# A change to a kernel

A Trainium2 kernel in raw Bass. Each change is traced through the code before it is run; then its result is given, and at the end why.

## The inputs

From the reference program:

~~~python
D_MODEL = 1024
BATCH = 1
SEQ = 256
DEPTH = 2
GRID_W = 64
CTX_LEN = 256
Q_BLOCK = 128
ROPE_BASE = 10000.0
EPS = 1e-6
MLA_HEADS = 8
MLA_NOPE = 64
MLA_ROPE = 32
MLA_QK = MLA_NOPE + MLA_ROPE
MLA_V = 64
MLA_Q_RANK = 384
MLA_KV_RANK = 256
GQA_HEADS = 8
GQA_KV_HEADS = 2
GQA_GROUP = GQA_HEADS // GQA_KV_HEADS
GQA_DIM = 64
FOUR_GROUPS = 4
FOUR_GROUP_DIM = 128
FOUR_WIDTH = FOUR_GROUPS * FOUR_GROUP_DIM
D_FF = 2816
CONV_W = 3
N_BRANCH = 3
KV_COLS = MLA_KV_RANK + MLA_ROPE + 2 * GQA_KV_HEADS * GQA_DIM
Q_COLS = MLA_Q_RANK + GQA_HEADS * GQA_DIM
FOUR_START = KV_COLS + Q_COLS
GATE_START = FOUR_START + FOUR_WIDTH
IN_COLS = GATE_START + N_BRANCH * D_MODEL
A_HEADS = 8
A_HEAD_DIM = 64
A_WIDTH = A_HEADS * A_HEAD_DIM
DILATED_PATTERNS = ((128, 1), (512, 4), (2048, 16))
A_HALF_STEPS = 64
A_BLOCK = 64
REL_BUCKETS = 32
REL_MAX_DISTANCE = 1024
B_HEADS = 4
B_KEY_DIM = 128
B_VAL_DIM = 256
B_K_WIDTH = B_HEADS * B_KEY_DIM
B_V_WIDTH = B_HEADS * B_VAL_DIM
CHUNK = 32
def setup_inputs(seed=0):
    out = dict(first_inputs(seed))
    for name, value in second_inputs(seed + 1).items():
        if name != "x":
            out[name + "_2"] = value
    return out
def setup_inputs(seed=0):
    import zlib
    import numpy as np
    out = dict(_drawn_inputs(seed))
    spreads = {}
    factors = {'ctx': 2.968,
     'b_mod': 3.808,
     'g_norm1': 8.0,
     'g_norm2': 6.056,
     'g_cq': 8.0,
     'g_ckv': 8.0,
     'g_qn_mla': 8.0,
     'g_kn_mla': 8.0,
     'g_qn_gqa': 8.0,
     'g_kn_gqa': 8.0,
     'conv_b': 8.0,
     'gla_gate_up_2': 2.674,
     'gla_gate_bias_2': 7.741,
     'gla_norm_2': 28.764,
     'hgrn_lower_bounds_2': 8.0,
     'hgrn_norm_2': 25.542,
     'rel_bias_2': 8.0}
    for name, (base, spread) in spreads.items():
        noise = np.random.default_rng([zlib.crc32(name.encode()), seed]).standard_normal(out[name].shape)
        drawn = base * np.exp(spread * noise) if base else spread * noise
        out[name] = __import__('jax').numpy.asarray(drawn.astype(out[name].dtype))
    for name, factor in factors.items():
        out[name] = (out[name] * factor).astype(out[name].dtype)
    return out
~~~

## The kernel

This version passes the check below. Parts that the changes do not touch are left out, as marked.

~~~python
from contextlib import ExitStack
import concourse.bass as bass
import numpy as np
from concourse import mybir
F32 = mybir.dt.float32
F32R = mybir.dt.float32r
U32 = mybir.dt.uint32
ALU = mybir.AluOpType
ACT = mybir.ActivationFunctionType
AX = mybir.AxisListType
P = 128
D = 1024
# ... lines 13 to 20 left out
GQA_KV, GQA_DIM = 2, 64
# ... lines 22 to 27 left out
D_FF = 2816
KF = D_FF // P
# ... lines 30 to 49 left out
BUCKETS = 32
# ... lines 51 to 57 left out
WIDE = 512
# ... lines 59 to 74 left out
X_UPDATES = 24
# ... lines 76 to 147 left out
def two_block_kernel(nc, a, out):
    ctx = ExitStack()
    with ctx:
# ... lines 151 to 155 left out
        x_tok = sb("x_tok", [P, 4, D])
# ... lines 157 to 166 left out
        small = sb("small", [P, 96])
# ... lines 168 to 170 left out
        SIZES = (RING * SLOT, 2 * PAIRS * SLOT, 2 * KD * 512, 24576)
        RAW, SPLIT, ACTS, X = (sum(SIZES[:i]) for i in range(4))
        WORK = sum(SIZES)
        arena_at = -(-nc.sbuf_base // 32) * 32
        regions = [(at, sb(f"region{i}", [P, n])) for i, (at, n) in enumerate(zip((RAW, SPLIT, ACTS, X), SIZES))]
# ... lines 176 to 184 left out
        def view(at, *shape):
            return shaped(rows(P, at, int(np.prod(shape))), shape)
# ... lines 187 to 194 left out
        hT = parts("normed", ACTS, KD, 512)
# ... lines 196 to 201 left out
        first_w = [view(at, CHUNK8) for at in [RAW + s * SLOT for s in range(RING)] + [SPLIT + s * SLOT for s in range(2 * PAIRS)]
                   + [ACTS + s * CHUNK8 for s in range(FIRST_MOD - RING - 2 * PAIRS)]]
# ... lines 204 to 215 left out
        lat_squares = view(X, 2560)
        w_ukv_sb = view(X + 16000, 2, 1024)
        proj = view(X + 8192, 4, AT_GATE)
        latkv = view(X + 20096, 2, 512)
        pr, prT = view(X + 18048, 2, 512), view(X + 19072, 2, 512)
        lat_n = view(X + 18048, 2, D)
        o_sb = view(X + 20096, D)
        rope_p = view(X + 19328, 2, HEADS * ROPE)
        squared = [view(X + 21120, 768), view(X + 18816, 512)]
        turned_gqa_in = view(X + 21888, 512)
        raw = [view(X + 22400, 768), view(X + 18048, 768)]
        rope_t = view(X + 23168, 2, 512)
        dft_l = view(X + 16000, 2, 512)
        gate_rows = rows(2 * KD, X + 17024, 512)
        foT = parts("fourier_out", X + 20096, 4, 512)
        yT = parts("merged", X + 8192, KD, 512)
        sg = view(X + 16384, 3, 512)
        tmp = view(X + 17920, 2, 512)
        y_sum = view(X + 18944, 2, 512)
        mT = view(X, KF, 512)
        mT_parts = (rounded("ffn_mid_coarse", X + KF * 512, KF, 512), rounded("ffn_mid_fine", X, KF, 512))
        conv_a, conv_v = view(X + 2 * KF * 512, 2, 512), view(X + 2 * KF * 512 + 1024, 2, 512)
        gate_b = [view(X + 18432, 2, D), view(ACTS, 2, D)]
        piece = [view(X + 16384, 2, WIDE), view(ACTS + 2 * D, 2, WIDE)]
        lnb = x_tok[:, 2:4, :]
        xT = parts("x_turned", ACTS, KD, SEQ)
        sgT = view(ACTS + 4096, KM, SEQ)
        resets = view(ACTS + 7168, 512)
        ones = view(ACTS + 7680, P)
        tri = nc.alloc_sbuf_tensor_at("tri", [P, 2, P], U32, offset=arena_at + 4 * (ACTS + 7840))
        y2T = parts("mixed", X, KM, SEQ)
        decay = [[view(X + 6144 + (6 * d + j) * 512, 512) for j in range(6)] for d in range(2)]
        sT = view(X + 12288, 2, 2 * GROUP, P)
        totals, spans = [[view(X + 13312 + (2 * e + d) * 2 * GROUP * CHUNKS, 2, GROUP * CHUNKS) for d in range(2)]
                         for e in range(2)]
        osb = view(X + 15360, D)
        osq = view(X + 16384, D)
        rsd = view(X + 17408, 512)
        qbT, kbT = view(X + 17920, 4, SEQ), view(X + 18944, 4, SEQ)
        vb = view(X + 19968, 2, D)
        gate_ab = view(X + 22016, 2, 4, SEQ)
        lrT = rows(2 * GATE_RANK, X + 24064, SEQ)
        up_sb = shaped(rows(2 * GATE_RANK, X + 16384, 2 * 512), (2, 512))
        zt = view(X + 1024, D)
        biasH = view(X + 6144, 2, HEADS, SEQ)
        qaT, kaT = view(X + 10240, 4, SEQ), view(X + 11264, 4, SEQ)
# ... lines 262 to 275 left out
        gemm_done = sem("gemm_done")
# ... lines 277 to 282 left out
        x_done = sem("x_done")
        zeros_ready, gains_ready, tables_ready, gqa_ready = sem("zeros_ready"), sem("gains_ready"), sem("tables_ready"), sem("gqa_ready")
        roots_ready, xn_ready = sem("roots_ready"), sem("xn_ready")
        h_coarse, h_ready, act_coarse = sem("h_coarse"), sem("h_ready"), sem("act_coarse")
# ... lines 287 to 293 left out
        tri_loaded, ln_loaded, ln_root = sem("tri_loaded"), sem("ln_loaded"), sem("ln_root")
# ... lines 295 to 300 left out
        out_saved = sem("out_saved")
# ... lines 302 to 309 left out
        def _(pe):
# ... lines 311 to 426 left out
            def xn_transposes(t):
                seen_next(xn_ready)
                for half in range(2):
                    transposes([xn[:, t % 2, k * P:(k + 1) * P] for k in range(4 * half, 4 * half + 4)])
# ... lines 431 to 488 left out
            def heads_prep(l):
                tiles = prep_tiles(l)
                def products(kind, t):
# ... lines 492 to 494 left out
                    for half in range(2):
                        if kind == "k":
                            latent_product(latkv, t, w_ukv_sb, 2, 512, 512 * half)
                        else:
                            latent_product(latq, t, w_uq_sb, 3, 384, 384 * half)
# ... lines 500 to 513 left out
            def attend(l):
# ... lines 515 to 527 left out
                def after(i):
                    if i % 16 == 15:
                        evacuated()
                        for half in range(2):
                            transposes([o_sb[:, k * P:(k + 1) * P] for k in range(4 * half, 4 * half + 4)])
# ... lines 533 to 641 left out
            def ffn_down(l):
# ... lines 643 to 661 left out
                seen[m_done].next(KF)
# ... lines 663 to 674 left out
            first_transposes(1)
            first_product(5)
            first_product(6)
            first_transposes(2)
            xn_transposes(0)
            first_product(7)
            first_transposes(3)
            for l in range(DEPTH):
                norm(4, project=True, started=int(l == 0))
                project(l)
                latents(l)
                heads_prep(l)
                attend(l)
                if l == 0:
                    mod_chunk(last=True)
                    gate_transposes()
                fourier(l)
                merge(l)
                mix_out(l)
# ... lines 694 to 703 stand in the diff
                w = split_weights(KD, COLS)
                for j in range(2):
                    feature_product(w, KD, j * P, xT, SEQ)
            def tokens():
                w = split_weights(KD, COLS)
                for t in range(2):
                    token_product(xT, t, w, COLS)
            def scan_scores(d):
                e_run, e_q, e_last, e_k, span2, span3 = decay[d]
                older, newer = (0, 1) if d == 0 else (1, 0)
                tiles = [(h, t) for t in range(2) for h in range(GROUP)]
                seen_next(qe_ready)
                ps = begin()
                for j, (h, t) in enumerate(tiles):
                    c = h * SEQ + t * P
                    nc.tensor.matmul(ps[:, j * P:(j + 1) * P], e_k[:, c:c + P], e_q[:, c:c + P], start=True, stop=True,
                                     skip_group_check=True)
                seen_next(kd_ready)
                seen_next(qd_ready)
# ... lines 723 to 752 left out
                                                  sT[:, int(src != t), src * GROUP + h, :], start=(src == 0), stop=(src == 1),
                                                  skip_group_check=True)
                mm.then_inc(scan_read, 1)
            def scan_norm(V):
                seen_next(o_sq)
                ps = begin()
                nv = V // P
                for h in range(GROUP):
                    for vh in range(nv):
                        un = h * nv + vh
                        mm = nc.tensor.matmul(ps[:, h * SEQ:(h + 1) * SEQ], ones, osq[:, un * SEQ:(un + 1) * SEQ],
                                              start=(vh == 0), stop=(vh == nv - 1))
                end(mm)
            held = pb[4:6]
            def out_part(part, accs):
                w = split_weights(WIDE_ROWS, WIDE)
                for t in range(2):
                    mm = token_rows(accs[t][:, :], y2T, WIDE_ROWS * part, t, w, WIDE_ROWS, WIDE, part == 0, part == OUT_PARTS - 1)
                    if part == OUT_PARTS - 1:
# ... lines 772 to 778 stand in the diff
                features()
            for _ in range(2):
                tokens()
            pe.wait_ge(up_loaded, 32)
            for d in range(2):
                for h in range(B_HEADS):
                    ps = begin()
                    end(nc.tensor.matmul(ps[:, 0:SEQ], up_sb[:, d, h * P:(h + 1) * P], lrT, start=True, stop=True))
            for _ in range(2):
                features()
            evacuated()
            filled = [0]
            def fill():
                features() if filled[0] < 4 else tokens()
                filled[0] += 1
            def turned_out(i):
                if i % HEADS == HEADS - 1:
                    evacuated()
                    transposes([oa[:, i // HEADS, k * P:(k + 1) * P] for k in range(4)])
# ... lines 798 to 802 left out
            for _ in range(2):
                features()
            for grp in range(2):
                for d in range(2):
                    scored = scan_scores(d)
                    if grp == 0:
                        features()
                    elif d == 0:
                        seen_next(y_ready, 2)
                        out_part(0, held)
                if grp:
                    scan_norm(B_VAL)
                scan_out(B_VAL, vb[:, :, grp * 512:(grp + 1) * 512], pb[6:8], scored)
            rest = [begin() for _ in range(2)]
            out_part(0, rest)
            scan_norm(B_VAL)
            seen_next(y_ready)
            out_part(1, held)
            out_part(1, rest)
# ... lines 822 to 828 stand in the diff
            for _ in range(3):
                features()
            for g in range(C_GROUPS):
                v = c_in[g % 2][:, C_V, :].rearrange("p (t n) -> p t n", t=2)
                more, gates = g + 1 < C_GROUPS, g + 2 < C_GROUPS
                for d in range(2):
                    scored = scan_scores(d)
                if more:
                    features()
                else:
                    seen_next(y_ready, 2)
                    out_part(0, held)
                scan_out(C_DIM, v, [pb[6 + g % 2]], scored)
                if not more:
                    rest = [begin() for _ in range(2)]
                    out_part(0, rest)
                if more:
                    tokens()
                    features()
# ... lines 848 to 858 left out
        def _(act):
# ... lines 860 to 863 left out
            seen = {s: Tally(s) for s in (x_done, h_ready, raw_ready, ssh_ready, max_done, pT_done, mid_ready, lng_ready,
                                          f_ready, d_ready, scan_read, ln_root, y_ready)}
# ... lines 866 to 869 left out
            act.dma_start(x_tok[:, 0:2, :], a["x"][0].rearrange("(t p) d -> p t d", p=P)).then_inc(x_loaded, 16)
# ... lines 871 to 880 left out
            def step(ins):
                ins.then_inc(act_done, 1)
                done.next()
# ... lines 884 to 913 left out
            def sqrt_table():
                step(nc.scalar.activation(small[:, 94:95], eps[:, 0:1], ACT.Sqrt))
            def squares_of_x(tiles, updates=None):
                for t in tiles:
                    if updates:
                        act.wait_ge(x_done, updates - len(tiles) + t + 1)
                    step(nc.scalar.activation(squares[:, t * D:(t + 1) * D], x_tok[:, t, :], ACT.Square, accum_out=small[:, t:t + 1]))
            def roots_of_x(t0, t1):
                nc.scalar.activation(small[:, 4 + t0:4 + t1], small[:, t0:t1], ACT.Sqrt, scale=1.0 / D,
                                     bias=eps[:, 0:1]).then_inc(roots_ready, 1)
            def norm(l, second, nt, updates):
                if updates:
                    sqrt_table()
                    squares_of_x(range(nt), updates)
# ... lines 928 to 978 left out
            def latent_roots(l):
# ... lines 980 to 982 left out
                for t in range(4):
                    step(nc.scalar.activation(lat_squares[:, t * KV_RANK:(t + 1) * KV_RANK], proj[:, t, AT_CKV:AT_CKV + KV_RANK],
                                              ACT.Square, accum_out=small[:, 16 + t:17 + t]))
                    if t < full:
                        at = 4 * KV_RANK + t * Q_RANK
                        step(nc.scalar.activation(lat_squares[:, at:at + Q_RANK], proj[:, t, AT_CQ:AT_CQ + Q_RANK], ACT.Square,
                                                  accum_out=small[:, 20 + t:21 + t]))
                settle()
                nc.scalar.activation(small[:, 24:28], small[:, 16:20], ACT.Sqrt, scale=1.0 / KV_RANK,
                                     bias=eps[:, 0:1]).then_inc(roots_ready, 1)
                nc.scalar.activation(small[:, 28:28 + full], small[:, 20:20 + full], ACT.Sqrt, scale=1.0 / Q_RANK,
# ... lines 994 to 1018 left out
            def heads_prep(l):
                tiles = prep_tiles(l)
                def raw_of(s):
                    kind, t = tiles[s]
                    dst = raw[s % 2]
                    if kind == "q":
                        for half in range(2):
                            b, ps = take()
                            read(nc.scalar.copy(dst[:, half * 384:(half + 1) * 384], ps[:, 0:384]), b)
# ... lines 1028 to 1030 left out
                    for half in range(2):
                        b, ps = take()
                        kv = ps[:, :].rearrange("p (h d) -> p h d", h=4)
                        step(nc.scalar.copy(rv[:, 4 * half:4 * half + 4, 0:NOPE], kv[:, :, 0:NOPE]))
                        at = AT_CQ if half else AT_CKV
# ... lines 1036 to 1045 left out
                def roots_of(kind):
                    seen_next(ssh_ready)
                    for which in range(2):
                        heads, d = (GQA_HEADS_OF[kind], GQA_DIM) if which else (HEADS, MLA_QK)
                        scale, e = (1.0 / d, 0) if kind == "k" else (1.0, 1 + which)
                        m = nc.scalar.activation(small[:, 16 + 8 * which:16 + 8 * which + heads],
                                                 small[:, 8 * which:8 * which + heads],
# ... lines 1053 to 1064 left out
                def turned_gqa(kind, t):
# ... lines 1066 to 1071 left out
                    if kind == "k":
                        read(copy(kT[:, HEADS, t * P:(t + 1) * P], ps[:, 0:P], slice(0, P)), b)
                    else:
                        per = HEADS // GQA_KV
                        for g in range(GQA_KV):
                            rows_of = slice(g * GQA_DIM, (g + 1) * GQA_DIM)
# ... lines 1078 to 1093 left out
            def attend(l):
                def after(i):
                    if i % 16 == 15:
                        for half in range(2):
                            coarse_of(oT[0][:, i // 16, 4 * half:4 * half + 4, :])
                heads_loop(16 * items_of(l), pr, prT, lambda i: 512 if i < 32 else 256, None, mod_chunk,
                           MOD_FILLS if l == 0 else (), after, True)
            def heads_loop(heads, p_sb, pT_sb, keys_of, s_in, fill, fills, after, scaled=False):
                made = []
                for i in range(heads + 2):
                    if i < heads:
# ... lines 1105 to 1111 left out
                        nc.scalar.activation(p_sb[:, J % 2, 0:nk], src, ACT.Exp, bias=small[:, at + J % 4:at + 1 + J % 4],
                                             scale=q_scale[:, i // 16, i % 16:i % 16 + 1] if scaled else 1.0,
                                             accum_out=small[:, 52 + J % 4:53 + J % 4]).then_inc(exp_done, 1)
# ... lines 1115 to 1162 left out
            def ffn_up(l):
# ... lines 1164 to 1171 left out
                def pair(f, used):
# ... lines 1173 to 1179 left out
                    for j in range(2):
                        middle(conv_v, j, f + j + KF)
# ... lines 1182 to 1192 left out
                seen[mid_ready].next(KF)
# ... lines 1194 to 1223 left out
            updates = 0
            for l in range(DEPTH):
                norm(l, 0, 4, updates)
# ... lines 1227 to 1238 left out
                updates += D // WIDE * items_of(l)
                norm(l, 1, items_of(l), updates)
                ffn_up(l)
                ffn_down(l)
                updates += D // WIDE * items_of(l)
                seen[y_ready].next(KD)
            def turn_x():
                for t in range(2):
                    for half in range(2):
                        coarse_of(xT[0][:, 4 * half:4 * half + 4, t * P:(t + 1) * P])
# ... lines 1249 to 1297 left out
            def out_tail(following):
# ... lines 1299 to 1307 left out
                for t in range(2):
                    u.event()
                    seen_next(ln_root)
                    nc.scalar.activation(small[:, 80 + t:81 + t], small[:, 73 + 2 * t:74 + 2 * t], ACT.Sqrt,
                                         bias=eps[:, 3:4]).then_inc(roots_ready, 1)
            turn_x()
# ... lines 1314 to 1369 left out
            turn_x()
# ... lines 1371 to 1420 left out
        def _(dve):
# ... lines 1422 to 1438 left out
            def step(ins):
                ins.then_inc(dve_done, 1)
                done.next()
            def settle():
                dve.wait_ge(dve_done, done.now())
            def link(ins):
                step(ins)
                settle()
# ... lines 1447 to 1455 left out
            def fine(size):
# ... lines 1457 to 1459 left out
                nc.vector.tensor_tensor(w_fi[:, p, 0:size], raw_w[:, s, 0:size], w_co[:, p, 0:size].bitcast(F32),
                                        ALU.subtract).then_inc(fine_ready, 1)
            def fine_of(acts, k0, k, t0, t):
                b, ps = take()
                seen_next(act_coarse)
                read(nc.vector.tensor_tensor(acts[1][:, k0:k0 + k, t0:t0 + t],
                                             ps[:, 0:k * t].rearrange("p (k t) -> p k t", k=k),
                                             acts[0][:, k0:k0 + k, t0:t0 + t].bitcast(F32), ALU.subtract), b)
            def split_here(parts, src):
                link(nc.vector.tensor_copy(parts[0], src))
                return nc.vector.tensor_tensor(parts[1], src, parts[0].bitcast(F32), ALU.subtract)
# ... lines 1471 to 1476 left out
            def mod_out(unit, l, c, n):
                b, ps = made(unit)
                at = slice(2 * c, 2 * (c + n))
# ... lines 1480 to 1482 left out
                link(nc.vector.tensor_reduce(mod_t[:, l, at, :], strips, AX.X, ALU.add))
                read(nc.vector.tensor_tensor(mod_t[:, l, at, :], mod_t[:, l, at, :], bias, ALU.add), b)
# ... lines 1485 to 1498 left out
            def gains(l, second):
                sec, g = (4, T_G2) if second else (1, T_G1)
                gain = cols[:, 2 * l, g:g + KD].rearrange("p (k s) -> p k s", s=1).to_broadcast([P, KD, 2])
                return nc.vector.scalar_tensor_tensor(out=mod_gain[:, l, second, :, :], in0=mod_t[:, l, sec * KD:(sec + 1) * KD, :],
                                                      scalar=1.0, in1=gain, op0=ALU.add, op1=ALU.mult)
            def xn_of(t):
                nc.vector.tensor_scalar(xn[:, t % 2, :], x_tok[:, t, :], small[:, 8 + t:9 + t], None, ALU.mult).then_inc(xn_ready, 1)
            def norm_begin(t0, t1):
                seen_next(roots_ready)
                link(nc.vector.reciprocal(small[:, 8 + t0:8 + t1], small[:, 4 + t0:4 + t1]))
# ... lines 1509 to 1525 left out
            def norm_out(l, t, second, used, unit=None):
# ... lines 1527 to 1534 left out
                for k in range(4, 8):
                    m = nc.vector.tensor_scalar(affine[:, t % 2, k, :], ps[:, (k - 4) * P:(k - 3) * P],
                                                mod_gain[:, l, second, k, t // 2:t // 2 + 1],
                                                mod_t[:, l, 3 * KD * second + k, t // 2:t // 2 + 1], ALU.mult, ALU.add)
# ... lines 1539 to 1543 left out
                at = slice(t * P, (t + 1) * P)
                link(nc.vector.tensor_copy(hT[0][:, 4:8, at], affine[:, t % 2, 4:8, :]))
                seen_next(h_coarse)
                nc.vector.tensor_tensor(hT[1][:, :, at], affine[:, t % 2, :, :], hT[0][:, :, at].bitcast(F32),
                                        ALU.subtract).then_inc(h_ready, 1)
# ... lines 1549 to 1565 left out
            def latent_begin(l):
# ... lines 1567 to 1569 left out
                step(nc.vector.reciprocal(small[:, 56:60], small[:, 24:28]))
                link(nc.vector.reciprocal(small[:, 60:60 + full], small[:, 28:28 + full]))
                for t in range(2):
                    latent_rows(l, t)
            def latent_rows(l, t):
                m = nc.vector.tensor_scalar(lat_n[:, t % 2, 0:KV_RANK], proj[:, t, AT_CKV:AT_CKV + KV_RANK],
                                            small[:, 56 + t:57 + t], None, ALU.mult)
                if t < items_of(l):
                    step(m)
                    m = nc.vector.tensor_scalar(lat_n[:, t % 2, KV_RANK:KV_RANK + Q_RANK], proj[:, t, AT_CQ:AT_CQ + Q_RANK],
                                                small[:, 60 + t:61 + t], None, ALU.mult)
                m.then_inc(xn_ready, 1)
            def latents(l):
                full = items_of(l)
                used = []
                def turned(t):
                    skip()
                    if t < full:
                        b, ps = take()
                        for k in range(3):
                            m = nc.vector.tensor_scalar(latq[:, k, t * P:(t + 1) * P], ps[:, k * P:(k + 1) * P],
                                                        cols[:, 2 * l, T_CQ + k:T_CQ + k + 1], None, ALU.mult)
# ... lines 1592 to 1604 left out
            def heads_prep(l):
                tiles = prep_tiles(l)
                def sums_of(kind):
                    for which in range(2):
                        heads, d = (GQA_HEADS_OF[kind], GQA_DIM) if which else (HEADS, MLA_QK)
                        seen_next(sq_ready)
                        m = nc.vector.tensor_reduce(small[:, 8 * which:8 * which + heads],
                                                    squared[which][:, 0:heads * d].rearrange("p (h d) -> p h d", h=heads),
                                                    AX.X, ALU.add)
# ... lines 1614 to 1617 left out
                def rotate(dst, src, table, heads, half):
                    ra, rb = [rope_p[:, j].rearrange("p (h f e) -> p h f e", h=heads, f=2) for j in range(2)]
                    for part, factor in ((ra, 0), (rb, 1)):
                        by = table[:, factor:factor + 1, :].rearrange("p o (f e) -> p o f e", f=2).to_broadcast([P, heads, 2, half])
                        step(nc.vector.tensor_tensor(part, src, by, ALU.mult))
                    settle()
                    step(nc.vector.tensor_tensor(dst(0), ra[:, :, 0, :], rb[:, :, 1, :], ALU.subtract))
                    return nc.vector.tensor_tensor(dst(1), ra[:, :, 1, :], rb[:, :, 0, :], ALU.add)
# ... lines 1626 to 1629 left out
                def rotate_gqa(s):
# ... lines 1631 to 1634 left out
                    half = GQA_DIM // 2
                    table = rope_gqa[:, int(kind == "k"), 2 * t:2 * t + 2, :]
                    ra, rb = [rope_t[:, j, 0:heads * GQA_DIM].rearrange("p (h f e) -> p h f e", h=heads, f=2) for j in range(2)]
                    for part, factor in ((ra, 0), (rb, 1)):
                        by = table[:, factor:factor + 1, :].rearrange("p o (f e) -> p o f e", f=2).to_broadcast([P, heads, 2, half])
                        step(nc.vector.tensor_tensor(part, src, by, ALU.mult))
                    settle()
                    ov = out.rearrange("p (a g f e) -> p f g a e", g=GQA_KV, f=2, e=half)
                    av, bv = [v.rearrange("p (g a) f e -> p f g a e", g=GQA_KV) for v in (ra, rb)]
                    step(nc.vector.tensor_tensor(ov[:, 0], av[:, 0], bv[:, 1], ALU.subtract))
                    return nc.vector.tensor_tensor(ov[:, 1], av[:, 1], bv[:, 0], ALU.add)
# ... lines 1646 to 1652 left out
                for s, (kind, t) in enumerate(tiles):
# ... lines 1654 to 1679 left out
                    if kind == "q":
                        step(nc.vector.reciprocal(q_scale[:, t, :], small[:, 16:32]))
                    else:
                        link(nc.vector.reciprocal(small[:, 64:74], small[:, 16:26]))
                        heads = raw[s % 2].rearrange("p (h d) -> p h d", h=HEADS)
                        nc.vector.tensor_tensor(heads, heads, over_heads(small[:, 64:72], HEADS, MLA_QK), ALU.mult).then_inc(nrm_ready, 1)
                        keys = turned_gqa_in[:, 0:GQA_KV * GQA_DIM].rearrange("p (h d) -> p h d", h=GQA_KV)
                        src = keys if roped else proj[:, t, AT_KG:AT_KG + GQA_KV * GQA_DIM].rearrange("p (h d) -> p h d", h=GQA_KV)
                        nc.vector.tensor_tensor(keys, src, over_heads(small[:, 72:74], GQA_KV, GQA_DIM), ALU.mult).then_inc(gqa_ready, 1)
# ... lines 1689 to 1692 left out
            def attend(l):
                def after(i):
                    if i % 16 == 15:
                        for half in range(2):
                            fine_of([v[:, i // 16] for v in oT], 4 * half, 4, 0, P)
                heads_loop(16 * items_of(l), lambda i: 512 if i < 32 else 256, lambda i: o_sb[:, i % 16 * 64:i % 16 * 64 + 64], None,
                           mod_chunk, MOD_FILLS if l == 0 else (), after, True)
            def heads_loop(heads, keys_of, dst, bias, fill, fills, after, scaled=False):
                for i in range(heads + 3):
                    if i < heads:
# ... lines 1703 to 1706 left out
                        if bias is not None:
                            if i >= 2:
                                dve.wait_ge(exp_done, J - 2)
                            nc.vector.scalar_tensor_tensor(out=s_sb[:, J % 2, :], in0=src, scalar=A_DIM ** -0.5, in1=bias(i),
                                                           op0=ALU.mult, op1=ALU.add).then_inc(biased, 1)
# ... lines 1712 to 1714 left out
                        largest = nc.vector.tensor_reduce(small[:, 48 + J % 4:49 + J % 4], src, AX.X, ALU.max, negate=True)
                        if scaled:
                            link(largest)
                            largest = nc.vector.tensor_tensor(small[:, 88 + J % 4:89 + J % 4], small[:, 48 + J % 4:49 + J % 4],
                                                              q_scale[:, i // 16, i % 16:i % 16 + 1], ALU.mult)
                        largest.then_inc(max_done, 1)
                    if i >= 3:
                        b, ps = take()
                        J = n_max[0] - 3 if i < heads else n_max[0] - (heads + 2 - i)
                        link(nc.vector.reciprocal(small[:, 84 + J % 4:85 + J % 4], small[:, 52 + J % 4:53 + J % 4]))
                        read(nc.vector.tensor_scalar(dst(i - 3), ps[:, 0:64],
                                                     small[:, 84 + J % 4:85 + J % 4], None, ALU.mult), b)
# ... lines 1727 to 1737 left out
            def merge(l):
                n = items_of(l) * P
                with dve.Fori(0, KD // 2) as i:
# ... lines 1741 to 1743 left out
                    for f in range(2):
# ... lines 1745 to 1753 left out
                        for br in range(3):
# ... lines 1755 to 1757 left out
                            read(nc.vector.tensor_tensor(dst, sg[:, br, 0:n], ps[:, 0:n], ALU.mult), b)
                            dve.wait_ge(bank_read[b], u.reads_now(b))
                            if br:
                                link(nc.vector.tensor_tensor(y, y, dst, ALU.add))
# ... lines 1762 to 1766 left out
            def add_to_x(use, t, c, s, b, ps, k):
                gates, pieces = gate_b[use], piece[use]
                read(nc.vector.tensor_tensor(pieces[:, k % 2, :], ps[:, 0:WIDE], gates[:, s, bass.ds(c, WIDE)], ALU.mult), b)
                dve.wait_ge(bank_read[b], u.reads_now(b))
                xs = x_tok[:, t, bass.ds(c, WIDE)]
                nc.vector.tensor_tensor(xs, xs, pieces[:, k % 2, :], ALU.add).then_inc(x_done, 1)
# ... lines 1773 to 1783 left out
            def ffn_up(l):
                ns = items_of(l) // 2
                n = items_of(l) * P
                def taps(f, acc, j):
# ... lines 1788 to 1791 left out
                    link(nc.vector.scalar_tensor_tensor(out=a_s[:, :, 1:SEQ], in0=u_s[:, :, 0:SEQ - 1],
                                                        scalar=cols[:, 2 * l, bass.ds(f + T_TAP0, 1)],
                                                        in1=a_s[:, :, 1:SEQ], op0=ALU.mult, op1=ALU.add))
                    read(nc.vector.scalar_tensor_tensor(out=a_s[:, :, 0:SEQ - 1], in0=u_s[:, :, 1:SEQ],
                                                        scalar=cols[:, 2 * l + 1, bass.ds(f + T_TAP2, 1)],
                                                        in1=a_s[:, :, 0:SEQ - 1], op0=ALU.mult, op1=ALU.add), b)
                    return b
                def pair(f):
# ... lines 1800 to 1803 left out
                    for j in range(2):
                        b = taps(f + j + KF, conv_v, j)
                        dve.wait_ge(bank_read[b], u.reads_now(b))
                        seen_next(silu_done)
                        nc.vector.tensor_tensor(mT[:, bass.ds(f + j, 1), 0:n], conv_a[:, j, 0:n], conv_v[:, j, 0:n],
                                                ALU.mult).then_inc(mid_ready, 1)
# ... lines 1810 to 1845 left out
            nc.vector.memset(small[:, 95:96], 0.0).then_inc(mid_ready, 1)
# ... lines 1847 to 1863 left out
            read(nc.vector.tensor_tensor(diff_sb, ps[0:HEADS, 0:DIFFS], lncount_sb, ALU.add), b)
            dve.wait_ge(bank_read[b], u.reads_now(b))
            nc.vector.memset(small[:, 95:96], 0.0).then_inc(diff_ready, 1)
# ... lines 1867 to 1880 left out
            for l in range(DEPTH):
# ... lines 1882 to 1899 left out
                dve.wait_ge(x_done, n_x[0])
# ... lines 1901 to 1903 left out
                dve.wait_ge(x_done, n_x[0])
            assert n_x[0] == X_UPDATES
            nc.vector.memset(up_sb, 0.0).then_inc(up_cleared, 1)
            step(nc.vector.memset(ones, 1.0))
            link(nc.vector.memset(resets, 1.0))
            step(nc.vector.memset(resets.rearrange("p (c t) -> p c t", t=CHUNK)[:, :, 0:1], 0.0))
            def turn_x():
                for t in range(2):
                    for half in range(2):
                        fine_of(xT, 4 * half, 4, t * P, P)
# ... lines 1914 to 1917 left out
            def decays(d, g):
                run, mid, last = decay[d][0:3]
                scans[0] += 1
                if d == 0:
                    link(nc.vector.tensor_tensor_scan(run, resets, g, 0.0, ALU.mult, ALU.add))
                else:
                    link(nc.vector.tensor_tensor_scan(run[:, ::-1], resets, g[:, ::-1], 0.0, ALU.mult, ALU.add))
# ... lines 1925 to 1927 left out
                nc.vector.tensor_tensor(lv, rv[:, :, end:end + 1].to_broadcast(shape), rv, ALU.subtract).then_inc(d_ready, 1)
                nc.vector.tensor_tensor(mv, rv, rv[:, :, ref:ref + 1].to_broadcast(shape), ALU.subtract).then_inc(d_ready, 1)
# ... lines 1930 to 1932 left out
                step(nc.vector.tensor_tensor(far[:, :, 1:7:5], total[:, :, 2:6:3], total[:, :, 3:5], ALU.add))
# ... lines 1934 to 1937 left out
                nc.vector.tensor_tensor(far[:, :, 0:8:7], far[:, :, 1:7:5], total[:, :, 1:7:5], ALU.add).then_inc(d_ready, 1)
            def factors(d, scan, q, k):
                run, mid, last, inv, span2, span3 = decay[d]
                dve.wait_ge(exps_ready, 5 * scan + 4)
                nc.vector.tensor_tensor(last, last, k, ALU.mult).then_inc(kd_ready, 1)
                step(nc.vector.tensor_tensor(mid, mid, q, ALU.mult))
                nc.vector.tensor_tensor(inv, inv, k, ALU.mult).then_inc(qe_ready, 1)
                dve.wait_ge(exps_ready, 5 * scan + 5)
                nc.vector.tensor_tensor(run, run, q, ALU.mult).then_inc(qd_ready, 1)
                near = spans[d][:, 0, :].rearrange("p (a c) -> p a c", c=4)
                far = spans[d][:, 1, :].rearrange("p (h c) -> p h c", h=GROUP)
                for src, half in ((last, d), (run, 1 - d)):
                    seen_next(kd_ready if src is last else qd_ready)
                    o, i = [v.rearrange("p (a c t) -> p a c t", c=4, t=CHUNK)[:, :, 2 * half:2 * half + 2, :] for v in (span2, src)]
                    by = near[:, :, 2 * half:2 * half + 2].rearrange("p a (c o) -> p a c o", o=1).to_broadcast([P, 2 * GROUP, 2, CHUNK])
                    m = nc.vector.tensor_tensor(o, i, by, ALU.mult)
# ... lines 1954 to 1956 left out
                for src, t in ((last, d), (run, 1 - d)):
                    o, i = [v.rearrange("p (h c t) -> p h c t", h=GROUP, t=CHUNK)[:, :, 4 * t:4 * t + 4, :] for v in (span3, src)]
                    by = far[:, :, 4 * t:4 * t + 4].rearrange("p h (c o) -> p h c o", o=1).to_broadcast([P, GROUP, 4, CHUNK])
                    m = nc.vector.tensor_tensor(o, i, by, ALU.mult)
# ... lines 1961 to 1976 left out
            def norm_roots(root):
                dve.wait_ge(bank_read[root[0]], root[1])
                link(nc.vector.reciprocal(rsd, rsd))
            def scan_norm(V, f0, gain0, gates):
# ... lines 1981 to 1984 left out
                for vh in range(nv):
                    step(nc.vector.tensor_tensor(ov[:, :, vh, :], ov[:, :, vh, :], rb, ALU.mult))
                settle()
                for un in range(units):
                    o = osb[:, un * SEQ:(un + 1) * SEQ]
                    step(nc.vector.scalar_tensor_tensor(out=o, in0=o, scalar=cols[:, 4, gain0 + un:gain0 + un + 1],
                                                        in1=gates[:, un, :], op0=ALU.mult, op1=ALU.mult))
# ... lines 1992 to 1998 left out
            def out_rows(t, c, ps):
                xs = x_tok[:, t, c * WIDE:(c + 1) * WIDE]
                return nc.vector.scalar_tensor_tensor(out=xs, in0=xs, scalar=DEEPNORM_ALPHA, in1=ps[:, :], op0=ALU.mult, op1=ALU.add)
            def out_stats(t, c):
                at = 16 + 12 * t + 6 * c
                step(nc.vector.bn_stats(small[:, at:at + 6], x_tok[:, t, c * WIDE:(c + 1) * WIDE]))
            def out_tail(l, norm, rest, following):
                fine(CHUNK8)
                u.event()
                norm()
                u.event()
                fine(CHUNK8)
                fine(CHUNK8)
                dve.wait_ge(ln_loaded, 32 * (l + 1))
                for t in range(2):
                    dve.wait_ge(gemm_done, u.event())
                    link(out_rows(t, 0, pb[4 + t]))
                    out_stats(t, 0)
                for t in range(2):
                    dve.wait_ge(gemm_done, u.event())
                    b = rest[t]
                    read(out_rows(t, 1, pb[b]), b)
                    dve.wait_ge(bank_read[b], u.reads_now(b))
                    out_stats(t, 1)
                    if t and following:
# ... lines 2024 to 2036 stand in the diff
                chunk()
            for d in range(2):
                for h in range(B_HEADS):
                    b, ps = take()
                    at = T_GATE_BIAS + d * B_HEADS + h
                    read(nc.vector.tensor_scalar(gate_ab[:, d, h, :], ps[:, 0:SEQ], cols[:, 4, at:at + 1], None, ALU.add), b)
            for d in range(2):
                chunk()
                seen_next(abs_ready)
                z = gate_ab[:, d, :, :]
                nc.vector.scalar_tensor_tensor(out=z, in0=z, scalar=0.0, in1=zt.rearrange("p (h t) -> p h t", h=B_HEADS),
                                               op0=ALU.min, op1=ALU.subtract).then_inc(lng_ready, 1)
            dve.wait_ge(bias_loaded, 32)
            def turned_out(i):
                if i % HEADS < HEADS - 1:
                    return
                at = slice(i // HEADS * P, (i // HEADS + 1) * P)
                b, ps = take()
                read(nc.vector.tensor_tensor(ya, ps[:, :].rearrange("p (k t) -> p k t", k=4), sgT[:, 0:4, at], ALU.mult), b)
# ... lines 2056 to 2099 left out
            nc.vector.tensor_tensor(lbv[:, 0, :], cols[:, 4, T_LB + C_HEADS:T_LB + 2 * C_HEADS], cols[:, 4, T_LB:T_LB + C_HEADS],
                                    ALU.subtract).then_inc(lb_diff, 1)
            dve.wait_ge(lb_ready, 1)
            link(nc.vector.tensor_scalar(lbv[:, 2, :], lbv[:, 1, :], -1.0, 1.0, ALU.mult, ALU.add))
            turn_x()
            def forget(g):
                c = c_in[g % 2]
                evacuated()
                for d in range(2):
                    for h in range(GROUP):
                        hd, at = GROUP * g + h, slice(h * SEQ, (h + 1) * SEQ)
                        step(nc.vector.tensor_scalar(c[:, C_G + d, at], c[:, C_K + d, at], lbv[:, 2, hd:hd + 1],
                                                     lbv[:, 1, hd:hd + 1], ALU.mult, ALU.add))
                    settle()
                    nc.vector.tensor_scalar(c[:, C_K + d, :], c[:, C_G + d, :], -1.0, 1.0, ALU.mult, ALU.add).then_inc(f_ready, 1)
# ... lines 2115 to 2166 left out
        def _(pool):
# ... lines 2168 to 2173 left out
            for l in range(DEPTH):
                rows(2 * l, T_TAP0, a["conv_w"][l, 0], 2 * KF)
                rows(2 * l, T_TAP1, a["conv_w"][l, 1], 2 * KF)
# ... lines 2177 to 2180 left out
                rows(2 * l + 1, T_TAP2, a["conv_w"][l, 2], 2 * KF)
                rows(2 * l + 1, T_CONVB, a["conv_b"][l], 2 * KF)
# ... lines 2183 to 2197 left out
            updates = 0
            heads = 0
            for l in range(DEPTH):
                if l:
                    pool.wait_ge(x_done, updates)
# ... lines 2203 to 2211 left out
                for j, kind in enumerate(("q", "k")):
                    for table, rope, which, d in ((rope_mla, rope_m, 0, ROPE), (rope_gqa, rope_g, 1, GQA_DIM)):
# ... lines 2214 to 2216 left out
                        nc.gpsimd.tensor_tensor(table[:, j].rearrange("p a (f e) -> p a f e", f=2), turns, gain,
                                                ALU.mult).then_inc(tables_ready, 1)
# ... lines 2219 to 2233 left out
                def gates(use):
                    for s in range(items_of(l) // 2):
                        src = bass.AP(gate_dram.tensor, (2 * l + use) * 2 * D + s * P, [[0, P], [2 * P, KD], [1, P]])
                        pool.dma_start(gate_b[use][:, s, :].rearrange("p (k n) -> p k n", k=KD), src).then_inc(gates_loaded, 16)
                pool.wait_ge(y_ready, KD * (l + 1))
                gates(0)
                updates += D // WIDE * items_of(l)
                pool.wait_ge(x_done, updates)
                made = KF * l
# ... lines 2243 to 2246 left out
                def fine(f):
                    nc.gpsimd.tensor_tensor(mid(mT_parts[1], f), mid(mT, f), mid(mT_parts[0], f).bitcast(F32),
                                            ALU.subtract).then_inc(m_done, 1)
                pool.wait_ge(mid_ready, made + 2)
                coarse(0)
                with pool.Fori(0, KF - 1) as i:
                    pool.wait_ge(mid_coarse, i + (made + 1))
                    pool.wait_ge(mid_ready, i + (made + 3))
                    coarse(i + 1)
                    fine(i)
                pool.wait_ge(mid_coarse, made + KF)
                fine(KF - 1)
                gates(1)
                updates += D // WIDE * items_of(l)
            pool.wait_ge(x_done, updates)
            for t in range(2):
                src = bass.AP(diff_dram.tensor, t * P, [[1, P], [DIFFS, HEADS], [1, SEQ]])
                pool.wait_ge(diff_saved, 16)
                pool.dma_start(biasH[:, t, :, :], src).then_inc(bias_loaded, 16)
            pool.wait_ge(up_cleared, 1)
            for d in range(2):
                pool.dma_start(up_sb[d * GATE_RANK:(d + 1) * GATE_RANK, d, :], a["gla_gate_up_2"][0, d]).then_inc(up_loaded, 16)
            pool.dma_start(tri[:, :, :], a["c_tri"].rearrange("p (s n) -> p s n", s=2)).then_inc(tri_loaded, 16)
            def norm_rows(l):
# ... lines 2271 to 2282 stand in the diff
            kinds = {"mm": gemm_done, "fine": fine_ready}
            def load(pieces):
                if n[0] >= RING:
                    kind, v = slot_release[n[0] - RING]
                    sp.wait_ge(kinds[kind], v)
                fill(n[0] % RING, pieces)
                n[0] += 1
            def fill(s, pieces):
                at = 0
                for src in pieces:
                    k, w = src.shape[1], src.shape[2]
                    sp.dma_start(raw_w[:, s, at:at + k * w].rearrange("p (k n) -> p k n", k=k), src).then_inc(landed[s], 16)
                    at += k * w
            def stream(times, slots, pieces_of):
                first = n[0]
                for j in range(slots):
                    load(pieces_of(0, j))
                per = slot_release[first + slots][1] - slot_release[first][1]
                with sp.Fori(1, times) as i:
                    for j in range(slots):
                        kind, v = slot_release[first + slots + j - RING]
                        sp.wait_ge(kinds[kind], i * per + (v - per))
# ... lines 2305 to 2315 left out
            for c in range(RING, FIRST_MOD):
                if c == FIRST_MOD - 2:
                    chunks(kview(a["w_in"][0]), 0, COLS)
                sp.dma_start(first_w[c].rearrange("p (k n) -> p k n", k=KD),
                             w_mod[0][:, :, c * COLS:(c + 1) * COLS]).then_inc(first_landed[c - RING], 16)
            sp.dma_start(x_tok[:, 2:4, :], a["ctx"][0].rearrange("(t p) d -> p t d", p=P)).then_inc(ctx_loaded, 16)
# ... lines 2322 to 2348 left out
                rows = np.cumsum((0,) + DOWN_ROWS).tolist()
                stream(D // WIDE, len(DOWN_ROWS), lambda i, j: [w_down[:, rows[j]:rows[j + 1], bass.ds(i * WIDE, WIDE)]])
            def out_weights(w):
                for k in range(0, OUT_PARTS * WIDE_ROWS, WIDE_ROWS):
                    wide_chunks(w[:, k:k + WIDE_ROWS, :], 0, D, WIDE_ROWS)
            w_ab = kview(a["w_in_ab_2"][0])
            load([w_ab[:, :, AT_LR:AT_LR + P]])
            chunks(w_ab, AT_QA, AT_QB)
            chunks(w_ab, AT_GATE_AB, AT_GATE_AB + A_WIDTH)
            chunks(w_ab, AT_QB, AT_LR)
            chunks(w_ab, AT_GATE_AB + A_WIDTH, AT_GATE_AB + MIX)
            out_weights(kview(a["w_out_ab_2"][0]))
            w_c = kview(a["w_in_c_2"][0])
            early, late = (1, 2), (0, 3, 4)
            order = [(part, 0) for part in early]
            for g in range(C_GROUPS):
                order += [(part, g) for part in late] + [(part, g + 1) for part in early if g + 1 < C_GROUPS]
            for part, g in order:
                at = part * C_WIDTH + g * COLS
# ... lines 2368 to 2373 stand in the diff
    ang = 2 * np.pi * np.outer(tok, tok) / SEQ
    norm = 1.0 / np.sqrt(SEQ * P)
    dft_l = np.concatenate([np.cos(ang), np.sin(ang)], 1) * norm
    lane = np.arange(P)
    ang = 2 * np.pi * np.outer(lane, lane) / P
    dft_d = np.concatenate([np.cos(ang), -np.sin(ang)], 1)
    def rope(width):
        nf = width // 4
        inv = (f(ROPE_BASE) ** (-np.arange(nf, dtype=f) / f(nf))).astype(f)
        ang = np.concatenate([(tok // GRID_W).astype(f)[:, None] * inv, (tok % GRID_W).astype(f)[:, None] * inv], 1)
        return np.concatenate([np.cos(ang), np.sin(ang)], 1)
    dist = SEQ - 1 - np.arange(DIFFS)
    half, exact = BUCKETS // 2, BUCKETS // 4
    n = np.abs(dist)
    large = exact + (np.log(np.maximum(n, 1) / exact) / np.log(1024 / exact) * (half - exact)).astype(np.int32)
    bucket = np.where(dist > 0, half, 0) + np.where(n < exact, n, np.minimum(large, half - 1))
    onehot = (bucket[None, :] == np.arange(BUCKETS)[:, None])
    count = (n <= 64).astype(int) + (n % 4 == 0) * (n // 4 <= 64) + (n % 16 == 0) * (n // 16 <= 64)
    lncount = np.where(count > 0, np.log(np.maximum(count, 1)), MASKED)
# ... lines 2393 to 2422 left out
~~~

## The check

Each version is built for the chip and then run in the instruction-level simulator with its race detector on. The run must end, and the outputs must be finite and agree with the reference within bounds. A version can fail by a data race, a semaphore race, a deadlock, NaN or inf, wrong values, a read of memory that it has not written, or a refusal by the build. The simulator fills memory that was never written with NaN and refuses most reads of bytes that still belong to an earlier tile.

## Change 1, to the kernel above

~~~diff
--- before.py
+++ after.py
@@ -694,10 +694,10 @@
                 norm(items_of(l))
                 ffn_up(l)
                 ffn_down(l)
-            def turn_x(*updates):
+            def turn_x(updates_of):
                 for t in range(2):
-                    pe.wait_ge(x_done, updates[t])
                     for half in range(2):
+                        pe.wait_ge(x_done, updates_of(t, half))
                         transposes([x_tok[:, t, k * P:(k + 1) * P] for k in range(4 * half, 4 * half + 4)])
                 evacuated()
             def features():
@@ -772,7 +772,7 @@
                         end(mm)
                 if part < OUT_PARTS - 1:
                     end(mm)
-            turn_x(X_UPDATES, X_UPDATES)
+            turn_x(lambda t, half: X_UPDATES - 1 + t)
             w = split_weights(KD, P)
             feature_product(w, KD, 0, xT, SEQ)
             for _ in range(4):
@@ -822,7 +822,7 @@
             seen_next(y_ready)
             out_part(2, held)
             out_part(2, rest)
-            turn_x(X_UPDATES + 1, X_UPDATES + 2)
+            turn_x(lambda t, half: X_UPDATES + 2 * t + half + 1)
             for _ in range(3):
                 features()
             tokens()
@@ -2024,13 +2024,18 @@
                         fine(following)
                     settle()
                     nc.vector.bn_aggr(small[:, 72 + 2 * t:74 + 2 * t], small[:, 16 + 12 * t:28 + 12 * t]).then_inc(ln_root, 1)
+                    halves = [slice(c * WIDE, (c + 1) * WIDE) for c in range(D // WIDE)]
+                    dve.wait_ge(ln_root, 2 * l + t + 1)
+                    for at in halves:
+                        xs = x_tok[:, t, at]
+                        step(nc.vector.scalar_tensor_tensor(out=xs, in0=xs, scalar=small[:, 72 + 2 * t:73 + 2 * t], in1=lnb[:, 0, at],
+                                                            op0=ALU.subtract, op1=ALU.mult))
                     seen_next(roots_ready)
                     link(nc.vector.reciprocal(small[:, 82 + t:83 + t], small[:, 80 + t:81 + t]))
-                    xs = x_tok[:, t, :]
-                    link(nc.vector.tensor_scalar(xs, xs, small[:, 72 + 2 * t:73 + 2 * t], small[:, 82 + t:83 + t],
-                                                 ALU.subtract, ALU.mult))
-                    link(nc.vector.tensor_tensor(xs, xs, lnb[:, 0, :], ALU.mult))
-                    nc.vector.tensor_tensor(xs, xs, lnb[:, 1, :], ALU.add).then_inc(x_done, 1)
+                    for at in halves:
+                        xs = x_tok[:, t, at]
+                        nc.vector.scalar_tensor_tensor(out=xs, in0=xs, scalar=small[:, 82 + t:83 + t], in1=lnb[:, 1, at],
+                                                       op0=ALU.mult, op1=ALU.add).then_inc(x_done, 1)
             turn_x()
             chunk(units=1)
             for _ in range(6):
@@ -2271,12 +2276,8 @@
                 pool.dma_start(lnb[:, 0, :], row_bcast(a["ln_gain_2"], l * D, D)).then_inc(ln_loaded, 16)
                 pool.dma_start(lnb[:, 1, :], row_bcast(a["ln_bias_2"], l * D, D)).then_inc(ln_loaded, 16)
             norm_rows(0)
-            pool.wait_ge(x_done, updates + 2)
+            pool.wait_ge(x_done, updates + 4)
             norm_rows(1)
-            for t in range(2):
-                pool.wait_ge(x_done, updates + 3 + t)
-                pool.dma_start(out[0, t * P:(t + 1) * P, :], x_tok[:, t, :]).then_inc(out_saved, 16)
-            pool.wait_ge(out_saved, 32)
         @block.sync
         def _(sp):
             n = [0]
@@ -2368,6 +2369,12 @@
                 load([w_c[:, :, at:at + COLS]])
             out_weights(kview(a["w_out_c_2"][0]))
             assert n[0] == len(slot_release), (n[0], len(slot_release))
+            for t in range(2):
+                for half in range(2):
+                    sp.wait_ge(x_done, X_UPDATES + 4 + 2 * t + half + 1)
+                    at = slice(half * WIDE, (half + 1) * WIDE)
+                    sp.dma_start(out[0, t * P:(t + 1) * P, at], x_tok[:, t, at]).then_inc(out_saved, 16)
+            sp.wait_ge(out_saved, 64)
 def constants():
     f = np.float32
     tok = np.arange(SEQ)
~~~

### Trace

1. The diff in order.
- PE `turn_x` takes `updates_of(t, half)` and waits on `x_done` before each half's four transposes of `x_tok`.
- The first PE call changes from thresholds 24, 24 to 23 for t=0 and 24 for t=1.
- The second call changes from 25, 26 to 25, 26, 27, 28.
- DVE `out_tail` now does two half-row `(x-mean)*gain` steps, the reciprocal, then two half-row `x*rstd+bias` steps. Each of the last two increments `x_done`.
- Pool `norm_rows(1)` waits for `updates + 4`, and Pool's output stores go.
- SP gains four output DMAs on `out_saved`, with a final wait for 64.

2. The count of `x_done` before the second block. Each `add_to_x` increments once, and each phase adds `D // WIDE * items_of(l)`. Layer 0 has 4 items: 8 + 8 = 16. Layer 1 has 2 items: 4 + 4 = 8. The total is 24, which matches `X_UPDATES`. The down-projection weights stream as `stream(D // WIDE, ..., bass.ds(i * WIDE, WIDE))`, so the column block is the outer loop. The last four updates are then (c0,t0)=21, (c0,t1)=22, (c1,t0)=23, (c1,t1)=24. At 23 the whole row of token tile 0 is final, and at 24 tile 1 is. As a matter of `x_tok` data, 23 and 24 are the exact thresholds. The body of DVE `ffn_down` is left out, but this order agrees with the stream.

3. Does anything besides `x_tok` rest on the old wait for 24? After PE's transposes of tile 0, ACT runs `coarse_of(xT[0][:, 4 * half:4 * half + 4, t * P:(t + 1) * P])`. The destination is `xT = parts("x_turned", ACTS, KD, SEQ)`: two parts of 8*256 = 2048 words, which fill ACTS to ACTS+4096, since `sgT` starts at ACTS+4096.
The second update buffers are `gate_b[1] = view(ACTS, 2, D)`, words 0..2047 of ACTS, and `piece[1] = view(ACTS + 2 * D, 2, WIDE)`, words 2048..3071. Pool loads `gates(1)` after the FFN middle, so use 1 belongs to the down projection. `gate_b[0]` at X+18432 would lie inside the FFN middle parts (X..X+22528), which confirms it.

4. Update 24 by hand. The product of (c1,t1) ends on PE. DVE reads PSUM and `gate_b[1][:, 0, 512:1024]`, ACTS words 512..1023, and writes one 512-word slot of `piece[1]`. It waits for `bank_read`, then adds that slot to `x_tok[:, 1, 512:1024]` and increments `x_done` to 24.
In the new version PE passes its wait at 23, once update 23 is complete. It transposes tile 0, half 0, and ACT may copy the result. The store of k=0..3, t=0 covers words k*256..k*256+127 of the coarse part.
- If the coarse part is at ACTS, k=2 and k=3 write 512..639 and 768..895, inside the gate row that update 24 reads.
- If it is at ACTS+2048, k=0,1 write 2048..2175 and 2304..2431 (slot 0), and k=2,3 write 2560..2687 and 2816..2943 (slot 1). Either slot that update 24 uses is hit.
The placement inside `parts` is not printed, but both placements overlap.

5. Does another wait order ACT's copy behind update 24? The printed ACT `turn_x` has no `x_done` wait; its chain is PE's transpose completion, and PE waited only for 23. PE's own order puts the (c1,t1) product before the transposes, but says nothing of when DVE has read the gate or the piece. The transposes' bank is a different one from the bank that update 24 is still reading, so `bank_read` of the latter does not gate the first copy. `dve.wait_ge(x_done, n_x[0])` stands on DVE and holds only DVE's later writes, such as `fine_of`. ACT's `norm` waits are for earlier counts, because each runs before its layer's FFN. The bodies of `coarse_of`, ACT `ffn_down` and ACT lines 1249 to 1297 are left out; no printed line holds the copy for 24. The Trainium skill's overview page says that engines run in parallel and synchronise only through semaphores, so this pair is unordered. In the old code the wait for 24 before tile 0 was what ordered it.

6. The second turn. Old tile-level counts 25 and 26 become half-level 25..28. `X_UPDATES + 2 * t + half + 1` gives 25, 26, 27, 28, the order in which DVE increments. Transposes k=0..3 read columns 0..511, exactly half 0. By then `gate_b` and `piece` are dead, and `xT` was last read by projections that precede the tail in PE order. This turn closes.

7. The new DVE arithmetic. The first pair reads the mean from `small[:, 72+2t]`. `bn_aggr` increments `ln_root`, and the wait for `2 * l + t + 1` runs 1, 2, 3, 4, matching one increment per tile. That covers the Vector page's warning that a same-engine scalar can be read stale. `link(reciprocal)` settles `dve_done`, which includes both `step`s, so the second pair reads finished `x_tok` and a finished reciprocal. Algebra: ((x-mean)*gain)*rstd + bias equals the old result up to rounding. `in1` and `in0` are SBUF fp32 on the same partitions, with one pointer scalar and one fp32 tensor each; both forms are legal.

8. The `lnb` reload. Pool waits for 28, after all four bias reads of tail 0. The gain reads precede them and were settled. `lnb` occupies `x_tok[:, 2:4, :]`, disjoint from tiles 0 and 1. This closes too.

9. The output stores. SP waits for 29, 30, 31, 32. Tail 1 ends at 24+4+4 = 32, so each half is final when it is stored. Four DMAs of 16 give 64, and the final wait is for the full sum, so partial completion cannot satisfy it. The weight loads ahead of them on SP do not depend on these stores, so no cycle appears.

10. Weighing. The tail, counts, reload and stores hold. The lowered threshold for tile 0 leaves ACT's write of `xT[0]` in ACTS unordered with DVE's update 24, which still uses `gate_b[1]` and `piece[1]` there. A race detector is expected to report this on the first turn, before any value difference is seen. The remaining doubt is an unseen ACT wait for 24. The forecast is a data race.

Verdict before the run: it fails with a data race (chance of passing: 14 in 100).

### Result

The version failed with a data race.

~~~text
RaceCondition: Single-core race (core 0)
WRITE(x_turned_coarse_60) without proper synchronization with prior op READ(region2) which is DVE instruction #1342, but this WRITE is only synchronized with DVE instructions through #1341.
Prior Instruction I-14648 : DVE TensorTensor wait:S[gemm_done]>=R[DVE_tmp_14645] out=[dt.float32@region2_set+2560:[[8192, 128], [1, 512]]] in=[dt.float32@bank2_set:[[512, 128], [1, 512]], dt.float32@region2_set:R[DVE_tmp_14637][[8192, 128], [1, 512]]] op=AluOpType.mult  update:S[bank_read2]++1
Current Instruction I-11185 : ACT TensorCopy wait:S[gemm_done]>=636 out=[dt.float32r@x_turned_coarse_60_set:[[2048, 128], [256, 4], [1, 128]]] in=[dt.float32@bank3_set:[[512, 128], [1, 512]]]  update:S[act_coarse]++1
~~~

## Trying a fix

Steps 4 and 5 found this: DVE #1342 is update 24's multiply, reading the gate in `region2` (ACTS), and ACT's `x_turned_coarse_60` copy is ordered only through #1341. ACT must wait for 24 before its first copy; waiting there keeps PE's early transposes.

~~~diff
--- before.py
+++ after.py
@@ -1311,4 +1311,5 @@
                     nc.scalar.activation(small[:, 80 + t:81 + t], small[:, 73 + 2 * t:74 + 2 * t], ACT.Sqrt,
                                          bias=eps[:, 3:4]).then_inc(roots_ready, 1)
+            act.wait_ge(x_done, X_UPDATES)
             turn_x()
             split(CHUNK8)
~~~

Update 24's increment follows its gate read and its use of `piece[1]`, so ACT's wait orders every store into `xT[0]` after both. PE's product and DVE's update precede the count and need nothing from this copy, so no cycle appears. DVE's later increments of `x_done` follow the 24 counted. PE at 23 still rests on the likely column-outer order in left-out `ffn_down`, and the new tail has not yet run; a pass is expected. Chance of passing: 88 in 100.

The patched version passed the check.

The run confirms the added ACT wait and, with it, the early transposes at 23; the patched version was not run on a chip. The patch cures the fault: update 24's reads now precede ACT's copies. It gives up the overlap of tile 0's copies with update 24. Restoring 24 in PE's first `turn_x` call would also do, but would lose the early transposes. The order inside `ffn_down` stays an inference, which the pass supports.

## Why change 1 failed

The deciding rule comes from the Trainium skill's overview page: engines run in parallel, and unsynchronised access to the same memory is a real hazard. A final tile of `x_tok` says nothing of the scratch that the last update still reads. Before the change, PE's wait for 24 ahead of tile 0 covered those reads too, and ACT inherited that order. A chip could multiply by overwritten gates; not run.

The trace in hindsight. The forecast of a data race was right, and steps 4 and 5 decided it. The message settles two doubts: the coarse part starts at ACTS, since only that placement meets the gate read, and no left-out ACT wait orders the copy. Step 2 inferred the update order from the weight stream with the DVE body left out; the message's slot 1 agrees with that order but does not prove it. The new tail, the `lnb` reload and the SP stores also stand in the patched version, which passed.

To carry over. When a change lowers a semaphore threshold because the tile read next is already final, check also what the remaining producers still read and write as scratch, and whether any engine released by the earlier wait writes over those words.
